# A change to a kernel

A Trainium2 kernel in raw Bass. Each change is traced through the code before it is run; then its result is given, and at the end why.

## The inputs

From the reference program:

~~~python
D_MODEL = 1024
BATCH = 1
SEQ = 1024
DEPTH = 1
S5_WIDTH = 512
S5_GROUP = 16
S5_GROUPS = S5_WIDTH // S5_GROUP
S5_STATE = 64
SGU_WIDTH = 512
SGU_HEADS = 4
SGU_HEAD_DIM = SGU_WIDTH // SGU_HEADS
SGU_CHUNK = 128
N_GROUPS = 4
EXPERTS_PER_GROUP = 8
N_EXPERTS = N_GROUPS * EXPERTS_PER_GROUP
TOP_K = 2
D_EXPERT = 512
MOE_BLOCK = 128
PLE_DIM = 256
IN_COLS = S5_WIDTH + 2 * SGU_WIDTH + 2 * D_MODEL
EPS = 1e-6
kernel_name = "hybrid_s5_sgu_hiermoe_ple"
~~~

The reference program's inputs, by name, type and shape:

~~~text
x: float32 [1, 1024, 1024]
p: float32 [1, 1, 1024, 256]
norm_mix: float32 [1, 1024]
w_in: float32 [1, 1024, 3584]
s5_a_re: float32 [1, 32, 64]
s5_a_im: float32 [1, 32, 64]
s5_log_dt: float32 [1, 32]
s5_b_re: float32 [1, 32, 64, 16]
s5_b_im: float32 [1, 32, 64, 16]
s5_c_re: float32 [1, 32, 16, 64]
s5_c_im: float32 [1, 32, 16, 64]
s5_d: float32 [1, 512]
w_glu: float32 [1, 512, 2048]
sgu_norm: float32 [1, 512]
sgu_w: float32 [1, 4, 128, 128]
sgu_b: float32 [1, 4, 128]
w_sgu_proj: float32 [1, 512, 1024]
w_out: float32 [1, 1024, 1024]
norm_ffn: float32 [1, 1024]
w_router_group: float32 [1, 1024, 4]
b_router_group: float32 [1, 4]
w_router_expert: float32 [1, 1024, 32]
b_router_expert: float32 [1, 32]
w_expert_gate: float32 [1, 32, 1024, 512]
w_expert_up: float32 [1, 32, 1024, 512]
w_expert_down: float32 [1, 32, 512, 1024]
norm_ple: float32 [1, 1024]
w_ple_gate: float32 [1, 1024, 1024]
w_ple_proj: float32 [1, 256, 1024]
norm_final: float32 [1024]
~~~

## The kernel

This version passes the check below. Parts that the changes do not touch are left out, as marked.

~~~python
import math
from contextlib import ExitStack
import concourse.bass as bass
from concourse import mybir
from concourse.alu_op_type import AluOpType as ALU
F32, F32R, I32, U32 = mybir.dt.float32, mybir.dt.float32r, mybir.dt.int32, mybir.dt.uint32
ACT = mybir.ActivationFunctionType
AX = mybir.AxisListType
P = 128
D = 1024
KD = D // P
SEQ = 1024
# ... lines 13 to 16 left out
FT = S5W // P
# ... lines 18 to 31 left out
class Counted:
    def __init__(self, eng, sem):
        self.eng, self.sem, self.base, self.n = eng, sem, 0, 0
# ... lines 35 to 37 left out
    def settle(self):
        self.eng.wait_ge(self.sem, self.base + self.n)
# ... lines 40 to 59 left out
def tile_pair_loop(eng, first, second, counted=None, per=0):
    first(0, 0)
    with eng.Fori(0, NT // 2 - 1) as i:
# ... lines 63 to 73 left out
def complex_product(eng, step, out_re, out_im, a_re, a_im, b_re, b_im, tmp0, tmp1):
    step.did(eng.tensor_tensor(tmp0, a_re, b_re, ALU.mult))
    step.did(eng.tensor_tensor(tmp1, a_im, b_im, ALU.mult))
    step.settle()
    step.did(eng.tensor_tensor(out_re, tmp0, tmp1, ALU.subtract))
    step.settle()
    step.did(eng.tensor_tensor(tmp0, a_re, b_im, ALU.mult))
    step.did(eng.tensor_tensor(tmp1, a_im, b_re, ALU.mult))
    step.settle()
    step.did(eng.tensor_tensor(out_im, tmp0, tmp1, ALU.add))
    step.settle()
def unit_length(eng, step, c, s, tmp0, tmp1):
    step.did(eng.tensor_tensor(tmp0, c, c, ALU.mult))
    step.did(eng.tensor_tensor(tmp1, s, s, ALU.mult))
    step.settle()
    step.did(eng.tensor_tensor(tmp0, tmp0, tmp1, ALU.add))
    step.settle()
    step.did(eng.tensor_scalar(tmp0, tmp0, -0.5, 1.5, ALU.mult, ALU.add))
    step.settle()
    step.did(eng.tensor_tensor(c, c, tmp0, ALU.mult))
    step.did(eng.tensor_tensor(s, s, tmp0, ALU.mult))
    step.settle()
def exponential(vec, step, out, x, t0, t1, t2, whole):
    def op(ins):
        step.did(ins)
        step.settle()
    op(vec.tensor_scalar(t0, x, -87.0, 88.0, ALU.max, ALU.min))
    op(vec.tensor_scalar(t1, t0, 1.0 / math.log(2.0), MAGIC, ALU.mult, ALU.add))
    op(vec.tensor_scalar(t1, t1, MAGIC, None, ALU.subtract))
    op(vec.scalar_tensor_tensor(t0, t1, -LN2HI, t0, ALU.mult, ALU.add))
    op(vec.scalar_tensor_tensor(t0, t1, -LN2LO, t0, ALU.mult, ALU.add))
    op(vec.tensor_scalar(t2, t0, 1.0 / math.factorial(7), None, ALU.mult))
    for k in range(6, 0, -1):
        op(vec.scalar_tensor_tensor(t2, t2, 1.0 / math.factorial(k), t0, ALU.add, ALU.mult))
    op(vec.tensor_scalar(t2, t2, 1.0, None, ALU.add))
    op(vec.tensor_scalar(whole, t1, 127.0, None, ALU.add))
    op(vec.tensor_scalar(whole, whole, 23, None, ALU.logical_shift_left))
    op(vec.tensor_tensor(out, t2, whole.bitcast(F32), ALU.mult))
def setup_block(nc, m, ins, dr):
    at, sem = m.at, m.sem
    xn_hi = at("xn_hi", [P, KD, SEQ], 0, F32R)
    xn_lo = at("xn_lo", [P, KD, SEQ], 32, F32R)
    e_re = at("e_re", [P, PAIRS, P], 64)
    e_im = at("e_im", [P, PAIRS, P], 72)
    o_re = at("o_re", [P, PAIRS, 9, GC], 80)
    o_im = at("o_im", [P, PAIRS, 9, GC], 89)
    w_re = at("w_re", [P, PAIRS, P], 98)
    w_im = at("w_im", [P, PAIRS, P], 106)
    ident = at("ident", [P, P], 207.25)
    mag8 = at("mag8", [P, PAIRS], 196.5)
    kpad = at("kpad", [GC, GROUPS, 15 * GC], 114)
    x = at("x_rows", [P, NT, D], 146)
    t9a = at("t9a", [P, PAIRS * 9 * GC], 178)
    t9b = at("t9b", [P, PAIRS * 9 * GC], 187)
    par = at("par", [P, P], 196.75)
    ldt = at("ldt", [P, 2], 197.25)
    par_t = at("par_t", [P, 96], 197.5)
    small = at("small", [P, 24, PAIRS], 198)
    whole = at("whole", [P, PAIRS], 199.5, I32)
    pw_re = at("pw_re", [P, PAIRS, 9], 200)
    pw_im = at("pw_im", [P, PAIRS, 9], 200.75)
    b_re = at("b_re", [P, PAIRS, GC], 201.5)
    b_im = at("b_im", [P, PAIRS, GC], 202.5)
    bb_re = at("bb_re", [P, PAIRS, GC], 203.5)
    bb_im = at("bb_im", [P, PAIRS, GC], 204.5)
    c_re = at("c_re", [P, PAIRS, GC], 205.5)
    ssq = at("ssq", [P, NT], 206.75)
    rstd = at("rstd", [P, NT], 206.875)
    gmix = at("gmix", [P, KD], 207)
    c_im = at("c_im", [P, PAIRS, GC], 144)
    zk = at("zk", [P, 4, PAIRS], 145)
    craw = at("craw", [P, 2, FT, 2, NS], 114)
    wt0 = at("wt0", [P, PAIRS, 64], 146)
    wt1 = at("wt1", [P, PAIRS, 64], 150)
    TILES = FT + 1
    columns = [f * P for f in range(FT)] + [2 * S5W]
    p_raw = at("a_p_raw", [P, TILES, KD, P], 122)
    p_hi, p_lo = at("a_p_hi", [P, 2, KD, P], 154, F32R), at("a_p_lo", [P, 2, KD, P], 162, F32R)
    p_out = at("a_p_out", [P, 2, SEQ], 170)
    s_const, s_par, s_b, s_c, s_x, s_g = (sem(f"a_{n}") for n in ("const", "par", "b", "c", "x", "g"))
    v_step, g_step, a_step = sem("a_v_step"), sem("a_g_step"), sem("a_a_step")
    s_cleared, s_par_in, s_par_t = sem("a_cleared"), sem("a_par_in"), sem("a_par_t")
    s_ct, s_phase, s_sin, s_ang = sem("a_ct"), sem("a_phase"), sem("a_sin"), sem("a_ang")
    s_e_made, s_et, s_et_copied = sem("a_e_made"), sem("a_et"), sem("a_et_copied")
    s_k_ready, s_k, s_k_copied, s_kd = sem("a_k_ready"), sem("a_k"), sem("a_k_copied"), sem("a_kd")
    s_sq, s_inv, s_xs, s_xt, s_hi, s_lo = (sem(f"a_{n}") for n in ("sq", "inv", "xs", "xt", "hi", "lo"))
# ... lines 160 to 165 stand in the diff
        block = local.enter_context(nc.Block())
        @block.sync
        def _(sp):
            xv = ins["x"][0].rearrange("(c p) d -> p c d", p=NT)
            for p in range(NT):
                sp.dma_start(x[:, p, :], xv[p]).then_inc(s_x, 16)
            sp.wait_ge(s_sq, 1)
            w_v = ins["w_in"][0].rearrange("(k p) c -> p k c", p=P)
            for f, col in enumerate(columns):
                sp.dma_start(p_raw[:, f, :, :], w_v[:, :, col:col + P]).then_inc(s_p_raw, 16)
            sp.wait_ge(s_powers, 1)
            for s in range(2):
                col = 2 * S5W + (s + 1) * P
                sp.dma_start(next_raw[:, s, :, :], w_v[:, :, col:col + P]).then_inc(s_next_raw[s], 16)
            sp.wait_ge(s_k_copied, GROUPS // 4)
            sp.dma_start(dr["kpad"], kpad[:, :, :]).then_inc(s_kd, 16)
            sp.wait_ge(s_kd, 16)
        @block.gpsimd
        def _(gp):
            step = Counted(gp, g_step)
            gp.memset(par[:, :], 0.0).then_inc(s_cleared, 1)
            step.did(gp.memset(ident[:, :], 0.0))
            step.settle()
            gp.affine_select(out=ident[:, :], in_=ident[:, :], compare_op=ALU.not_equal, fill=1.0, base=0,
                             pattern=[[-1, P]], channel_multiplier=1).then_inc(s_const, 1)
# ... lines 191 to 198 stand in the diff
                shape = [P, PAIRS, n]
                complex_product(gp, step, w_re[:, :, n:2 * n], w_im[:, :, n:2 * n],
                                w_re[:, :, 0:n], w_im[:, :, 0:n],
                                bc(zr.unsqueeze(2), shape), bc(zi.unsqueeze(2), shape),
                                wt0[:, :, 0:n], wt1[:, :, 0:n])
                if 2 * n < P:
# ... lines 205 to 210 stand in the diff
        @block.scalar
        def _(act):
            step = Counted(act, a_step)
            act.wait_ge(s_cleared, 1)
            pair_rows = lambda a: a[0].rearrange("(q h) n -> q (h n)", h=2)
            act.dma_start(par[0:16, :], pair_rows(ins["s5_a_re"])).then_inc(s_par, 16)
            act.dma_start(par[32:48, :], pair_rows(ins["s5_a_im"])).then_inc(s_par, 16)
            act.dma_start(ldt[64:80, :], ins["s5_log_dt"][0].rearrange("(q h) -> q h", h=2)).then_inc(s_par, 16)
            for i, name in enumerate(("s5_c_re", "s5_c_im")):
                for h in range(2):
                    act.dma_start(craw[:, i, :, h, :],
                                  ins[name][0].rearrange("(f g) c n -> (g c) f n", f=FT)).then_inc(s_c, 16)
            with nc.allow_non_contiguous_dma(reason="short vectors, channels across partitions"):
                act.dma_start(gmix[:, :], ins["norm_mix"][0].rearrange("(k p) -> p k", p=P)).then_inc(s_g, 16)
            act.dma_start(b_re[:, :, :], ins["s5_b_re"][0].rearrange("(q h) n c -> (h n) q c", h=2)).then_inc(s_b, 16)
            act.dma_start(b_im[:, :, :], ins["s5_b_im"][0].rearrange("(q h) n c -> (h n) q c", h=2)).then_inc(s_b, 16)
            for p in range(NT):
                if p == 0:
                    act.wait_ge(s_x, 16 * NT)
                step.did(act.activation(t9a[:, 0:D], x[:, p, :], ACT.Square, accum_out=ssq[:, p:p + 1]))
                step.settle()
            act.nop().then_inc(s_sq, 1)
            act.wait_ge(s_inv, 1)
            step.did(act.activation(rstd[:, :], rstd[:, :], ACT.Sqrt))
            step.settle()
            for p in range(NT):
                act.activation(x[:, p, :], x[:, p, :], ACT.Copy, scale=rstd[:, p:p + 1]).then_inc(s_xs, 1)
            act.wait_ge(s_g, 16)
            for n in range(2 * KD):
                k, half = n // 2, n % 2
                act.wait_ge(s_xt, n + 1)
                act.activation(xn_hi[:, k, half * HALF:(half + 1) * HALF], ps[:, n % 4, :], ACT.Copy,
                               scale=gmix[:, k:k + 1]).then_inc(s_hi, 1)
            act.wait_ge(s_ang, 1)
            step.did(act.activation(small[:, 2, :], small[:, 0, :], ACT.Sin))
            step.did(act.activation(small[:, 3, :], small[:, 1, :], ACT.Sin))
            step.settle()
            act.nop().then_inc(s_sin, 1)
            def weights_high(f):
                if f >= 2:
                    act.wait_ge(s_p_mm, 2 * f - 2)
                act.activation(p_hi[:, f % 2, :, :], p_raw[:, f, :, :], ACT.Copy).then_inc(s_p_hi, 1)
            act.wait_ge(s_xt, 2 * KD)
            act.wait_ge(s_p_raw, 16 * TILES)
            weights_high(0)
            weights_high(1)
            for f in range(TILES):
                if f >= 2:
                    act.wait_ge(s_p_out[f % 2], 16 * (f // 2))
                for half in range(2):
                    act.wait_ge(s_p_mm, 2 * f + half + 1)
                    act.activation(p_out[:, f % 2, half * HALF:(half + 1) * HALF], ps[:, P_BANK[f % 2] + half, :],
                                   ACT.Copy).then_inc(s_p_ev, 1)
                if f + 2 < TILES:
                    weights_high(f + 2)
                act.wait_ge(s_p_ev, 2 * f + 2)
                act.dma_start(dr["proj"][f * P:(f + 1) * P, :], p_out[:, f % 2, :]).then_inc(s_p_out[f % 2], 16)
            for s in range(2):
                act.wait_ge(s_p_out[s], 16 * ((TILES + 1 - s) // 2))
        @block.vector
        def _(vec):
            step = Counted(vec, v_step)
            def op(instruction):
                step.did(instruction)
                step.settle()
            tt, ts, stt = vec.tensor_tensor, vec.tensor_scalar, vec.scalar_tensor_tensor
            s = lambda i: small[:, i, :]
            vec.wait_ge(s_par, 48)
            op(vec.tensor_copy(par[64:80, :].rearrange("q (h n) -> q h n", h=2),
                               bc(ldt[64:80, :].unsqueeze(2), [16, 2, NS])))
            vec.nop().then_inc(s_par_in, 1)
            vec.wait_ge(s_par_t, 1)
            op(vec.tensor_copy(par_t[:, :], ps[:, 7, 0:96]))
            are, aim, ldt_t = par_t[:, 0:16], par_t[:, 32:48], par_t[:, 64:80]
            dt, mag, ang = s(4), s(5), s(6)
            exponential(vec, step, dt, ldt_t, s(10), s(11), s(12), whole[:, :])
            op(tt(s(13), are, dt, ALU.mult))
            exponential(vec, step, mag, s(13), s(10), s(11), s(12), whole[:, :])
            op(tt(ang, aim, dt, ALU.mult))
            op(ts(s(10), ang, 1.0 / (2.0 * math.pi), MAGIC, ALU.mult, ALU.add))
            op(ts(s(10), s(10), MAGIC, None, ALU.subtract))
            op(stt(s(0), s(10), -PI2A, ang, ALU.mult, ALU.add))
            op(stt(s(0), s(10), -PI2B, s(0), ALU.mult, ALU.add))
            op(stt(s(0), s(10), -PI2C, s(0), ALU.mult, ALU.add))
            op(ts(s(0), s(0), 3.1415925, -3.1415925, ALU.min, ALU.max))
            op(ts(s(1), s(0), 0.5, None, ALU.mult))
            vec.nop().then_inc(s_ang, 1)
            vec.wait_ge(s_sq, 1)
            op(ts(rstd[:, :], ssq[:, :], 1.0 / D, EPS, ALU.mult, ALU.add))
            vec.reciprocal(rstd[:, :], rstd[:, :]).then_inc(s_inv, 1)
            vec.wait_ge(s_ct, 1)
            for i, c in enumerate((c_re, c_im)):
                for h in range(2):
                    src = ps[64 * h:64 * h + 64, 5 + i, :].rearrange("n (q h c) -> n q h c", h=2, c=GC)[:, :, h, :]
                    op(vec.tensor_copy(c[64 * h:64 * h + 64, :, :], src))
            for n in range(2 * KD):
                k, half = n // 2, n % 2
                col = slice(half * HALF, (half + 1) * HALF)
# ... lines 309 to 319 stand in the diff
            op(ts(cs, s(10), -2.0, 1.0, ALU.mult, ALU.add))
            unit_length(vec, step, cs, sn, s(10), s(11))
            op(vec.memset(pw_re[:, :, 0:1], 1.0))
            op(vec.memset(pw_im[:, :, 0:1], 0.0))
            lb_re, lb_im = pw_re[:, :, 1], pw_im[:, :, 1]
            op(tt(lb_re, mag, cs, ALU.mult))
            op(tt(lb_im, mag, sn, ALU.mult))
            src_r, src_i = cs, sn
            for i, (dst_r, dst_i) in enumerate(((s(14), s(15)), (s(16), s(17)), (zk[:, 0, :], zk[:, 1, :]))):
                complex_product(vec, step, dst_r, dst_i, src_r, src_i, src_r, src_i, s(10), s(11))
                src_r, src_i = dst_r, dst_i
# ... lines 331 to 337 stand in the diff
                                pw_re[:, :, 1:n + 1], pw_im[:, :, 1:n + 1],
# ... lines 339 to 345 stand in the diff
            op(tt(s(10), s(10), s(11), ALU.add))
            op(vec.reciprocal(s(9), s(10)))
            op(tt(s(10), s(8), are, ALU.mult))
            op(tt(s(11), lb_im, aim, ALU.mult))
            op(tt(s(10), s(10), s(11), ALU.add))
            op(tt(s(18), s(10), s(9), ALU.mult))
            op(tt(s(10), lb_im, are, ALU.mult))
# ... lines 353 to 365 stand in the diff
                pr, pi = bc(pw_re[:, q, :].unsqueeze(3), shape), bc(pw_im[:, q, :].unsqueeze(3), shape)
                cr, ci = bc(c_re[:, q, :].unsqueeze(2), shape), bc(c_im[:, q, :].unsqueeze(2), shape)
                view = lambda t: t[:, 0:PAIRS // 2 * 9 * GC].rearrange("p (q k c) -> p q k c", k=9, c=GC)
                complex_product(vec, step, o_re[:, q, :, :], o_im[:, q, :, :], pr, pi, cr, ci, view(t9a), view(t9b))
                op(ts(o_im[:, q, :, :], o_im[:, q, :, :], -1.0, None, ALU.mult))
                vec.nop().then_inc(s_k_ready, 1)
            shape = [P, PAIRS, NT, GC]
            pr, pi = (bc(w[:, :, 0:NT].unsqueeze(3), shape) for w in (pw_re, pw_im))
            br, bi = bc(bb_re[:, :, :].unsqueeze(2), shape), bc(bb_im[:, :, :].unsqueeze(2), shape)
            view = lambda t: t[:, 0:PAIRS * P].rearrange("p (q k c) -> p q k c", k=NT, c=GC)
# ... lines 376 to 381 stand in the diff
                a, h = n // 2, n % 2
                vec.wait_ge(s_k, n + 1)
                vec.tensor_copy(kpad_v[:, 4 * a:4 * a + 4, h, 7 * GC:],
                                ps[0:GC, 4 + n % 2, :].rearrange("c (g w) -> c g w", g=4)).then_inc(s_k_copied, 1)
            for n in range(2 * PAIRS // 4):
                vec.wait_ge(s_et, n + 1)
                e = (e_re, e_im)[n // (PAIRS // 4)]
                q = n % (PAIRS // 4) * 4
                vec.tensor_copy(e[:, q:q + 4, :], ps[:, n % 2, :].rearrange("p (q c) -> p q c", q=4)).then_inc(s_et_copied, 1)
        @block.tensor
        def _(pe):
            pe.wait_ge(s_const, 1)
            pe.wait_ge(s_par_in, 1)
            pe.transpose(ps[:, 7, 0:96], par[0:96, :], ident[0:96, 0:96]).then_inc(s_par_t, 1)
            pe.wait_ge(s_c, 64)
            for i in range(2):
                for f in range(FT):
                    last = pe.transpose(ps[:, 5 + i, f * P:(f + 1) * P],
                                        craw[:, i, f, :, :].rearrange("p h n -> p (h n)"), ident[:, :])
            last.then_inc(s_ct, 1)
            pe.wait_ge(s_xs, NT)
            for n in range(2 * KD):
                k, half = n // 2, n % 2
                if n >= 4:
                    pe.wait_ge(s_lo, n - 3)
                for j in range(4):
                    last = pe.transpose(ps[:, n % 4, j * P:(j + 1) * P],
                                        x[:, half * 4 + j, k * P:(k + 1) * P], ident[:, :])
                last.then_inc(s_xt, 1)
            pe.wait_ge(s_lo, 2 * KD)
            def project(f):
                pe.wait_ge(s_p_lo, f + 1)
                for half in range(2):
                    col = slice(half * HALF, (half + 1) * HALF)
                    if f >= 2:
                        pe.wait_ge(s_p_ev, 2 * f + half - 3)
                    bank = ps[:, P_BANK[f % 2] + half, :]
                    for k in range(KD):
                        pe.matmul(bank, p_hi[:, f % 2, k, :], xn_hi[:, k, col], start=k == 0, stop=False)
                        pe.matmul(bank, p_hi[:, f % 2, k, :], xn_lo[:, k, col], start=False, stop=False)
                        last = pe.matmul(bank, p_lo[:, f % 2, k, :], xn_hi[:, k, col], start=False, stop=k == KD - 1)
                    last.then_inc(s_p_mm, 1)
            project(0)
            project(1)
            project(2)
            project(3)
            project(4)
            for n in range(GROUPS // 4):
                h = n % 2
                pe.wait_ge(s_k_ready, 1 if n < GROUPS // 8 else 2)
                if n >= 2:
                    pe.wait_ge(s_k_copied, n - 1)
                for j in range(4):
                    q, rows = n // 2 * 4 + j, slice(64 * h, 64 * h + 64)
                    dst = ps[0:GC, 4 + n % 2, j * P:(j + 1) * P]
                    taps = [o[rows, q, 0:NT, :].rearrange("p k c -> p (k c)") for o in (o_re, o_im)]
                    pe.matmul(dst, bb_re[rows, q, :], taps[0], start=True, stop=False)
                    last = pe.matmul(dst, bb_im[rows, q, :], taps[1], start=False, stop=True)
                last.then_inc(s_k, 1)
            pe.wait_ge(s_e_made, 1)
            for n in range(2 * PAIRS // 4):
                e = (e_re, e_im)[n // (PAIRS // 4)]
                if n >= 2:
                    pe.wait_ge(s_et_copied, n - 1)
                for j in range(4):
                    last = pe.transpose(ps[:, n % 2, j * P:(j + 1) * P], e[:, n % (PAIRS // 4) * 4 + j, :], ident[:, :])
                last.then_inc(s_et, 1)
    return dict(xn_hi=xn_hi, xn_lo=xn_lo, e_re=e_re, e_im=e_im, o_re=o_re, o_im=o_im, w_re=w_re, w_im=w_im,
                ident=ident, mag8=mag8, next_raw=next_raw, s_next_raw=s_next_raw)
def project_block(nc, m, ins, dr, t):
    at, sem = m.at, m.sem
    xn_hi, xn_lo, w_re, w_im, mag8 = t["xn_hi"], t["xn_lo"], t["w_re"], t["w_im"], t["mag8"]
    e_re, e_im, o_re, o_im = t["e_re"], t["e_im"], t["o_re"], t["o_im"]
    toep = at("toep", [P, GROUPS, P], 64)
    u = at("s5_in", [P, GROUPS, P], 114)
    h_re = at("h_re", [P, PAIRS, P], 130)
    h_im = at("h_im", [P, PAIRS, P], 138)
    raw, s_raw = t["next_raw"], t["s_next_raw"]
    w_hi = at("p_w_hi", [P, 2, KD, P], 154, F32R)
    w_lo = at("p_w_lo", [P, 2, KD, P], 162, F32R)
# ... lines 462 to 476 left out
    with ExitStack() as local:
# ... lines 478 to 500 left out
        def _(gp):
            for i in range(TURNS):
                for s in range(2):
                    gp.wait_ge(s_hi, i * 2 + (s + 1))
                    gp.tensor_tensor(w_lo[:, s, :, :], raw[:, s, :, :], w_hi[:, s, :, :].bitcast(F32),
                                     ALU.subtract).then_inc(s_split, 1)
# ... lines 507 to 522 left out
                for half in range(2):
                    act.wait_ge(s_acc, i * 4 + (2 * s + half + 1))
                    target = u_first if 2 * i + s == FT - 1 else out[:, s, :]
                    act.activation(target[:, half * HALF:(half + 1) * HALF], ps[:, 2 * s + half, :],
                                   ACT.Copy).then_inc(s_acc_free, 1)
                if 2 * i + s == FT - 1:
                    return
                act.wait_ge(s_acc_free, i * 4 + (4 + 2 * s + 2))
                rows = S5W + (i * 2 + s + 1) * P
                act.dma_start(dr["proj"][rows:rows + P, :], out[:, s, :]).then_inc(s_stored[s], 16)
            high(0, 0, first=True)
            high(0, 1, first=True)
            for i in range(TURNS - 1):
                for s in range(2):
                    evacuate(i, s)
                    high(i + 1, s)
            for s in range(2):
                evacuate(TURNS - 1, s)
        @block.vector
        def _(vec):
            step = Counted(vec, v_step)
            step.did(vec.memset(h_re[:, :, 0:1], 0.0))
            step.did(vec.memset(h_im[:, :, 0:1], 0.0))
            t0, t1, f_re, f_im = (tmp[:, i, :, :] for i in range(4))
            def product(out, a, b, c, d, op, x, y):
                step.did(vec.tensor_tensor(x, a, b, ALU.mult))
                step.did(vec.tensor_tensor(y, c, d, ALU.mult))
                step.settle()
                step.did(vec.tensor_tensor(out, x, y, op))
                step.settle()
            for a in range(PAIRS // 4):
                wr, wi = quad(w_re, a), quad(w_im, a)
                er, ei = (ps[:, 4 + 2 * (a % 2) + i, :].rearrange("p (q k) -> p q k", q=4) for i in range(2))
                vec.wait_ge(s_e, a + 1)
                product(f_re, er, wr, ei, wi, ALU.add, t0, t1)
                product(f_im, ei, wr, er, wi, ALU.subtract, t0, t1)
                vec.nop().then_inc(s_e_read, 1)
                for g, f in ((t0, f_re), (t1, f_im)):
                    for j in range(4):
                        decay = bc(mag8[:, 4 * a + j:4 * a + j + 1], [P, P])
                        step.did(vec.tensor_tensor_scan(g[:, j, :], decay, f[:, j, :], 0.0, ALU.mult, ALU.add))
                step.settle()
                cut, late = slice(0, P - 1), slice(1, P)
                g_re, g_im, wr, wi = t0[:, :, cut], t1[:, :, cut], wr[:, :, cut], wi[:, :, cut]
                x, y = f_re[:, :, cut], f_im[:, :, cut]
                product(quad(h_re, a)[:, :, late], g_re, wr, g_im, wi, ALU.subtract, x, y)
                product(quad(h_im, a)[:, :, late], g_re, wi, g_im, wr, ALU.add, x, y)
                vec.nop().then_inc(s_h, 1)
            u_v = u[:, :, :].rearrange("p (q h) k -> p q h k", h=2)
            for n in range(GROUPS // 4):
                vec.wait_ge(s_y, n + 1)
                vec.tensor_copy(u_v[:, n // 2 * 4:n // 2 * 4 + 4, n % 2, :],
                                ps[:, 4 + n % 4, :].rearrange("p (q k) -> p q k", q=4)).then_inc(s_y_out, 1)
        @block.tensor
        def _(pe):
            pe.nop().then_inc(s_acc_free, 4)
            def tile(i, s):
                pe.wait_ge(s_split, i * 2 + (s + 1))
                for half in range(2):
                    col = slice(half * HALF, (half + 1) * HALF)
                    pe.wait_ge(s_acc_free, i * 4 + (2 * s + half + 1))
                    bank = ps[:, 2 * s + half, :]
                    for k in range(KD):
                        pe.matmul(bank, w_hi[:, s, k, :], xn_hi[:, k, col], start=k == 0, stop=False)
                        pe.matmul(bank, w_hi[:, s, k, :], xn_lo[:, k, col], start=False, stop=False)
                        last = pe.matmul(bank, w_lo[:, s, k, :], xn_hi[:, k, col], start=False, stop=k == KD - 1)
                    last.then_inc(s_acc, 1)
            def state_inputs(a):
                if a >= 2:
                    pe.wait_ge(s_e_read, a - 1)
                for i, e in enumerate((e_re, e_im)):
                    for j in range(4):
                        for h in range(2):
                            q, rows = 4 * a + j, slice(64 * h, 64 * h + 64)
                            last = pe.matmul(ps[rows, 4 + 2 * (a % 2) + i, j * P:(j + 1) * P], e[:, q, rows],
                                             u[:, 2 * q + h, :], start=True, stop=True)
                last.then_inc(s_e, 1)
            tile(0, 0)
            pe.wait_ge(s_u, 16 * NT)
            state_inputs(0)
# ... lines 603 to 610 stand in the diff
            for n in range(GROUPS // 4):
                h = n % 2
                rows = slice(64 * h, 64 * h + 64)
                if n >= 4:
                    pe.wait_ge(s_y_out, n - 3)
                for j in range(4):
                    q = n // 2 * 4 + j
                    bank = ps[:, 4 + n % 4, j * P:(j + 1) * P]
                    pe.matmul(bank, toep[:, 2 * q + h, :], u[:, 2 * q + h, :], start=True, stop=False)
                    for o, hs in ((o_re, h_re), (o_im, h_im)):
                        last = pe.matmul(bank, o[rows, q, 1:9, :].rearrange("p k c -> p (k c)"), hs[rows, q, :],
                                         start=False, stop=hs is h_im)
                last.then_inc(s_y, 1)
    return dict(v=v, u_first=u_first, bn=bn, nw=nw, dskip=dskip, s_v=s_v, s_small=s_small)
def gating_block(nc, m, ins, dr, t):
    at, sem = m.at, m.sem
    ident = t["ident"]
    y_hi, y_lo = at("y_hi", [P, FT, SEQ], 64, F32R), at("y_lo", [P, FT, SEQ], 80, F32R)
    us_hi, us_lo = at("us_hi", [P, FT, SEQ], 96, F32R), at("us_lo", [P, FT, SEQ], 112, F32R)
    v, bn, nw, dskip, s_v, s_small = (t[n] for n in ("v", "bn", "nw", "dskip", "s_v", "s_small"))
    u = at("u_cm", [P, HEADS, SEQ], 128)
    yc, xs = at("y_conv", [P, FT, SEQ], 80), at("x_s5", [P, FT, SEQ], 64)
    v_tm = at("v_tm", [P, NT, HEADS, P], 162)
    wn, wp, ws_t = at("ws_rows", [P, HEADS, P], 144), at("ws_perm", [P, HEADS, P], 178), at("ws_t", [P, HEADS, P], 180)
    vst, vh = at("v_slice", [P, 2, HEADS, P], 182), at("v_norm", [P, 2, HEADS, P], 186)
    bp = at("b_perm", [P, HEADS, P], 192)
    xn_hi, xn_lo = t["xn_hi"], t["xn_lo"]
    u_raw = at("u_raw", [P, FT, KD, P], 96)
    FIRST = 2
    uw_hi, uw_lo = at("u_w_hi", [P, 2, KD, P], 112, F32R), at("u_w_lo", [P, 2, KD, P], 120, F32R)
    U_BANK = 6
    s_u_hi, s_u_lo, s_u_mm = sem("c_u_hi"), sem("c_u_lo"), sem("c_u_mm")
    tmp = at("c_tmp", [P, 4, HEADS * P], 197)
    ssq = at("c_ssq", [P, NT, HEADS], 205.25)
    rstd = at("c_rstd", [P, NT, HEADS], 205.5)
    s_u = [sem(f"c_u{f}") for f in range(FT)]
    s_w, s_yc, s_masked, s_wp, s_wt, s_t, s_g, s_y_hi, s_y, s_gu, s_vst, s_vt, s_sq, s_v_done, \
        s_inv, s_rstd, s_vh, s_mix, s_us, v_step, g_step = (sem(f"c_{n}") for n in (
            "w", "yc", "masked", "wp", "wt", "t", "g", "y_hi", "y", "gu", "vst", "vt", "sq",
            "v_done", "inv", "rstd", "vh", "mix", "us", "v_step", "g_step"))
    Y_POOL = 2
    chunk = lambda cm, k: cm[:, :, :].rearrange("c h (p j) -> c h p j", p=NT)[:, :, :, bass.ds(k * SC, SC)]
    phased = lambda ap: ap.rearrange("c h (p j) -> c h p j", p=NT)
    permuted = lambda ap: ap.rearrange("a h (c p) -> a h p c", p=NT)
    with ExitStack() as local:
        ps = local.enter_context(nc.psum_tensor("c_ps", [P, 8, HALF], F32))
        block = local.enter_context(nc.Block())
        @block.sync
        def _(sp):
            rows = lambda ap: ap.rearrange("(f p) s -> p f s", p=P)
            sp.dma_start(wn[:, :, :], ins["sgu_w"][0].rearrange("h t s -> t h s")).then_inc(s_w, 16)
            for f in range(1, FT):
                sp.dma_start(u_raw[:, f, :, :], ins["w_in"][0].rearrange("(k p) c -> p k c", p=P)
                             [:, :, S5W + f * P:S5W + (f + 1) * P]).then_inc(s_u[f], 16)
            sp.dma_start(yc[:, :, :], rows(dr["y"])).then_inc(s_yc, 16)
            sp.dma_start(xs[:, :, :], rows(dr["proj"][0:S5W, :])).then_inc(s_yc, 16)
        @block.gpsimd
        def _(gp):
            gp.wait_ge(s_w, 16)
            gp.affine_select(out=wn[:, :, :], in_=wn[:, :, :], compare_op=ALU.is_ge, fill=0.0, base=0,
                             pattern=[[0, HEADS], [-1, P]], channel_multiplier=1).then_inc(s_masked, 1)
            for f in range(1, FT):
                gp.wait_ge(s_u_hi, f)
                gp.tensor_tensor(uw_lo[:, f % 2, :, :], u_raw[:, f, :, :], uw_hi[:, f % 2, :, :].bitcast(F32),
                                 ALU.subtract).then_inc(s_u_lo, 1)
            step = Counted(gp, g_step)
            gp.wait_ge(s_small, 48)
            gp.wait_ge(s_gu, FIRST)
            gp.wait_ge(s_rstd, 1)
            with gp.Fori(0, NT // 2) as i:
                step.loop_body(i, 2)
                for s in range(2):
                    k = i * 2 + s
                    gp.wait_ge(s_mix, i * 2 + (s + 1))
                    step.did(gp.tensor_tensor(vh[:, s, :, :], v_tm[:, k, :, :],
                                              bc(rstd[:, k, :].unsqueeze(2), [P, HEADS, P]), ALU.mult))
                    step.settle()
                    gp.tensor_tensor(vh[:, s, :, :], vh[:, s, :, :], nw[:, :, :], ALU.mult).then_inc(s_vh, 1)
            step.loop_end(NT // 2)
            for f in range(Y_POOL):
                gp.wait_ge(s_y_hi, f + 1)
                gp.tensor_tensor(y_lo[:, f, :], yc[:, f, :], y_hi[:, f, :].bitcast(F32), ALU.subtract).then_inc(s_y, 1)
# ... lines 693 to 731 left out
        def _(vec):
# ... lines 733 to 755 left out
            with vec.Fori(0, NT // 2) as i:
                step.loop_body(i, 2 * 3)
                for s in range(2):
# ... lines 759 to 768 left out
                    vec.tensor_tensor(chunk(us_lo, k), phased(full), chunk(us_hi, k).bitcast(F32),
                                      ALU.subtract).then_inc(s_us, 1)
            step.loop_end(NT // 2)
            for f in range(Y_POOL, FT):
                vec.wait_ge(s_y_hi, f + 1)
                vec.tensor_tensor(y_lo[:, f, :], yc[:, f, :], y_hi[:, f, :].bitcast(F32), ALU.subtract).then_inc(s_y, 1)
# ... lines 775 to 817 left out
def merge_block(nc, m, ins, dr, t):
# ... lines 819 to 846 left out
    with ExitStack() as local:
# ... lines 848 to 883 left out
        def _(gp):
            gp.memset(zero[:, :], 0.0).then_inc(s_zero, 1)
            with gp.Fori(0, KD) as i:
                for r, j in enumerate(ORDER):
                    sl = slice(START[j], START[j] + DEPTH[j])
                    gp.wait_ge(s_hi, i * 5 + (r + 1))
                    gp.tensor_tensor(w_lo[:, sl, :], raw[:, sl, :], w_hi[:, sl, :].bitcast(F32),
                                     ALU.subtract).then_inc(s_split, 1)
            for k in range(WO_POOL):
                gp.wait_ge(s_wo_hi, k + 1)
                gp.tensor_tensor(wo_lo[:, k, :], wo_raw[:, k, :], wo_hi[:, k, :].bitcast(F32), ALU.subtract).then_inc(s_wo_lo, 1)
# ... lines 895 to 924 left out
        def _(vec):
# ... lines 926 to 950 left out
            for k in range(WO_POOL, KD):
                vec.wait_ge(s_wo_hi, k + 1)
                vec.tensor_tensor(wo_lo[:, k, :], wo_raw[:, k, :], wo_hi[:, k, :].bitcast(F32), ALU.subtract).then_inc(s_wo_lo, 1)
# ... lines 954 to 982 left out
def mixer_out_block(nc, m, ins, dr, t):
# ... lines 984 to 997 left out
    s_x, s_par, s_mg_hi, s_mg_split, s_mm, s_h, s_inv, s_rstd, s_xt, s_xtt, s_ev, s_rt, \
# ... lines 999 to 1003 left out
    with ExitStack() as local:
# ... lines 1005 to 1007 left out
        def _(sp):
# ... lines 1009 to 1013 left out
            def store(n, s):
                sp.wait_ge(s_xt, n + 1)
# ... lines 1016 to 1037 left out
        def _(gp):
            gp.nop().then_inc(s_mg_split, 2)
            with gp.Fori(0, NT // 2) as i:
                for s in range(2):
                    gp.wait_ge(s_mg_hi, i * 2 + (s + 1))
                    gp.tensor_tensor(mg_lo[:, s, :, :], mg[:, s, :, :], mg_hi[:, s, :, :].bitcast(F32),
                                     ALU.subtract).then_inc(s_mg_split, 1)
# ... lines 1045 to 1075 left out
        def _(vec):
# ... lines 1077 to 1081 left out
            def residual_and_norm(n, s):
# ... lines 1083 to 1096 left out
                vec.scalar_tensor_tensor(xt[:, s, :], row, rstd[:, one], g[:, :], ALU.mult, ALU.mult).then_inc(s_xt, 1)
# ... lines 1098 to 1103 left out
        def _(pe):
# ... lines 1105 to 1119 left out
            def transposes(n, s):
                pe.wait_ge(s_xt, n + 1)
# ... lines 1122 to 1150 left out
def routing_block(nc, m, ins, dr, t):
# ... lines 1152 to 1172 left out
    both, before, pos = (new(n, [P, NT, EXPERTS]) for n in ("both", "before", "pos"))
# ... lines 1174 to 1183 left out
    with ExitStack() as local:
# ... lines 1185 to 1210 left out
        def _(vec):
# ... lines 1212 to 1227 left out
            tt(g4a[:, :, :], gl, wide(a[:, :], NGRP), ALU.subtract).then_inc(s_e1, 1)
# ... lines 1229 to 1243 left out
            tt(c[:, :], gsum[:, :], a[:, :], ALU.subtract).then_inc(s_e2, 1)
# ... lines 1245 to 1264 left out
            op(tt(start[:, :], incl[:, :], extra[:, :], ALU.subtract))
# ... lines 1266 to 1277 left out
            op(tt(blk[:, :], blk[:, :], ek[:, :], ALU.subtract))
# ... lines 1279 to 1309 left out
def expert_block(nc, m, ins, dr, t):
# ... lines 1311 to 1325 left out
    (s_gu_hi, s_gu_lo, s_gu_used, s_dn_hi, s_dn_lo, s_dn_used, s_xg, s_xt, s_xt_hi, s_xt_lo, s_sig, s_t,
# ... lines 1327 to 1332 left out
    def load(eng, j, expert):
# ... lines 1334 to 1337 left out
        eng.dma_start(raw[:, j, :].rearrange("p (k f) -> p k f", k=w),
                      src[bass.ds(expert, 1), :, n, :].rearrange("o p k f -> (o p) k f")).then_inc(s_raw[j], 16)
    def load_gate_up(eng, e, expert):
        for j in range(4):
            eng.wait_ge(s_gu_lo, e * 8 + (-4 if j < 2 else 0))
            load(eng, j, expert)
    def load_down(eng, e, expert):
        for j in (4, 5):
            eng.wait_ge(s_dn_lo, e * 4 + (2 if j == 4 else 4))
            load(eng, j, expert)
    def store(eng, e):
        eng.wait_ge(s_y, e + 2)
        eng.dma_start(dr["yr"][bass.ds(e * BLK, BLK), :], y[:, :]).then_inc(s_y_out, 16)
    def overflow(eng, body):
        n_over = eng.value_load(over_n[0:1, 0:1], min_val=0, max_val=OVER)
        with eng.Fori(0, OVER) as b:
            with eng.If(n_over > b):
                body(b)
    with ExitStack() as local:
# ... lines 1357 to 1375 left out
        def _(gp):
            def gather(e):
                gp.wait_ge(s_xt, e + 1)
# ... lines 1379 to 1389 left out
        def _(act):
# ... lines 1391 to 1404 left out
            def x_high(e):
                act.wait_ge(s_xt, e + 2)
# ... lines 1407 to 1455 left out
        def _(vec):
            vec.nop().then_inc(s_dn_lo, 4)
            vec.nop().then_inc(s_hid, 1)
            def gu_low(e, k):
                vec.wait_ge(s_gu_hi, e * 8 + (k + 1))
                vec.tensor_tensor(gu_lo[:, k % GU, :, :], gate_up(k), gu_hi[:, k % GU, :, :].bitcast(F32),
                                  ALU.subtract).then_inc(s_gu_lo, 1)
            def dn_low(e, k):
                vec.wait_ge(s_dn_hi, e * 4 + (k + 1))
                vec.tensor_tensor(dn_lo[:, k, :, :], down(k), dn_hi[:, k, :, :].bitcast(F32), ALU.subtract).then_inc(s_dn_lo, 1)
# ... lines 1466 to 1470 left out
            def x_low(e):
                vec.wait_ge(s_xt_hi, e + 1)
                vec.tensor_tensor(xt_lo[:, :, :].rearrange("p (b k) c -> p b (k c)", b=2), ps[:, XT:XT + 2, :],
                                  xt_hi[:, :, :].rearrange("p (b k) c -> p b (k c)", b=2).bitcast(F32),
                                  ALU.subtract).then_inc(s_xt_lo, 1)
            def h_low(e):
                vec.wait_ge(s_ht_hi, e + 1)
                vec.tensor_tensor(ht_lo[:, :, :].rearrange("p k c -> p (k c)"), ps[:, HT, :],
                                  ht_hi[:, :, :].rearrange("p k c -> p (k c)").bitcast(F32), ALU.subtract).then_inc(s_ht_lo, 1)
# ... lines 1480 to 1511 left out
        def _(pe):
            pe.nop().then_inc(s_gu_used, 4)
            pe.nop().then_inc(s_dn_used, 4)
            pe.nop().then_inc(s_xt, 1)
            pe.nop().then_inc(s_y, 1)
            def x_transposes(e):
# ... lines 1518 to 1520 left out
                last.then_inc(s_xt, 1)
# ... lines 1522 to 1571 left out
def output_block(nc, m, ins, dr, t, out):
# ... lines 1573 to 1586 left out
    pt_hi, pt_lo = at("p_hi", [P, 2, KP, P], 178, F32R), at("p_lo", [P, 2, KP, P], 180, F32R)
# ... lines 1588 to 1596 left out
    (s_par, s_raw, s_whi, s_wsplit, s_y1, s_y2, s_h1, s_inv, s_rstd, s_xn, s_xt, s_x_hi, s_x_lo, s_mm,
# ... lines 1598 to 1600 left out
    with ExitStack() as local:
# ... lines 1602 to 1628 left out
        def _(gp):
            def split():
                for k in ON_POOL:
                    gp.wait_ge(s_whi, k + 1)
                    gp.tensor_tensor(w_lo[k], raw[k], w_hi[k].bitcast(F32), ALU.subtract).then_inc(s_wsplit, 1)
# ... lines 1634 to 1642 left out
        def _(act):
# ... lines 1644 to 1652 left out
            def norm(n, s):
# ... lines 1654 to 1657 left out
                act.wait_ge(s_xt, n + 1)
# ... lines 1659 to 1674 left out
        def _(vec):
# ... lines 1676 to 1679 left out
            def split(slices):
                for k in slices:
                    if k not in ON_POOL:
                        vec.wait_ge(s_whi, k + 1)
                        vec.tensor_tensor(w_lo[k], raw[k], w_hi[k].bitcast(F32), ALU.subtract).then_inc(s_wsplit, 1)
# ... lines 1685 to 1692 left out
            def combine(n, s):
# ... lines 1694 to 1707 left out
                step.did(vec.tensor_tensor(xt_lo[:, s, :, :].rearrange("p (b k) c -> p b (k c)", b=2), ps[:, XT:XT + 2, :],
                                  xt_hi[:, s, :, :].rearrange("p (b k) c -> p b (k c)", b=2).bitcast(F32), ALU.subtract))
                step.settle()
                vec.tensor_tensor(pt_lo[:, s, :, :], ps[:, PT, 0:KP * P].rearrange("p (k c) -> p k c", k=KP),
                                  pt_hi[:, s, :, :].bitcast(F32), ALU.subtract).then_inc(s_x_lo, 1)
# ... lines 1713 to 1728 left out
        def _(pe):
            pe.nop().then_inc(s_mm, 4)
            def transposes(n, s):
# ... lines 1732 to 1738 left out
                last.then_inc(s_xt, 1)
# ... lines 1740 to 1792 left out
~~~

## The check

Each version is built for the chip and then run in the instruction-level simulator with its race detector on. The run must end, and the outputs must be finite and agree with the reference within bounds. A version can fail by a data race, a semaphore race, a deadlock, NaN or inf, wrong values, a read of memory that it has not written, or a refusal by the build. The simulator fills memory that was never written with NaN and refuses most reads of bytes that still belong to an earlier tile.

## Change 1, to the kernel above

~~~diff
--- before.py
+++ after.py
@@ -160,6 +160,10 @@
     s_p_raw, s_p_hi, s_p_lo, s_p_mm, s_p_ev = (sem(f"a_p_{n}") for n in ("raw", "hi", "lo", "mm", "ev"))
     s_p_out = [sem(f"a_p_out{s}") for s in range(2)]
     next_raw, s_next_raw, s_powers = at("p_raw", [P, 2, KD, P], 146), [sem(f"b_raw{s}") for s in range(2)], sem("a_powers")
+    def weights_low(eng, f):
+        eng.wait_ge(s_p_hi, f + 1)
+        eng.tensor_tensor(p_lo[:, f % 2, :, :], p_raw[:, f, :, :], p_hi[:, f % 2, :, :].bitcast(F32),
+                          ALU.subtract).then_inc(s_p_lo, 1)
     P_BANK = (2, 6)
     with ExitStack() as local:
         ps = local.enter_context(nc.psum_tensor("a_ps", [P, 8, HALF], F32))
@@ -191,8 +195,10 @@
             step.did(gp.memset(w_re[:, :, 0:1], 1.0))
             step.did(gp.memset(w_im[:, :, 0:1], 0.0))
             step.settle()
+            gp.wait_ge(s_xt, 2 * KD)
+            gp.wait_ge(s_p_lo, 1)
+            weights_low(gp, 1)
             gp.wait_ge(s_phase, 1)
-            gp.wait_ge(s_xt, 2 * KD)
             zr, zi, z2r, z2i = zk[:, 0, :], zk[:, 1, :], zk[:, 2, :], zk[:, 3, :]
             n = 1
             while n < P:
@@ -205,6 +211,8 @@
                     complex_product(gp, step, z2r, z2i, zr, zi, zr, zi, wt0[:, :, 0], wt1[:, :, 0])
                     unit_length(gp, step, z2r, z2i, wt0[:, :, 0], wt1[:, :, 0])
                     zr, zi, z2r, z2i = z2r, z2i, zr, zi
+                if n in (4, 16, 32):
+                    weights_low(gp, {4: 2, 16: 3, 32: 4}[n])
                 n *= 2
             step.settle()
             gp.nop().then_inc(s_powers, 1)
@@ -309,11 +317,8 @@
                 vec.wait_ge(s_hi, n + 1)
                 stt(xn_lo[:, k, col], ps[:, n % 4, :], gmix[:, k:k + 1], xn_hi[:, k, col].bitcast(F32),
                     ALU.mult, ALU.subtract).then_inc(s_lo, 1)
-            def weights_low(f):
-                vec.wait_ge(s_p_hi, f + 1)
-                tt(p_lo[:, f % 2, :, :], p_raw[:, f, :, :], p_hi[:, f % 2, :, :].bitcast(F32), ALU.subtract).then_inc(s_p_lo, 1)
             vec.wait_ge(s_xt, 2 * KD)
-            weights_low(0)
+            weights_low(vec, 0)
             vec.wait_ge(s_sin, 1)
             cs, sn = s(7), s(2)
             op(tt(s(10), s(3), s(3), ALU.mult))
@@ -331,7 +336,6 @@
                 op(tt(mag8[:, :], mag if i == 0 else mag8[:, :], mag if i == 0 else mag8[:, :], ALU.mult))
             unit_length(vec, step, src_r, src_i, s(10), s(11))
             vec.nop().then_inc(s_phase, 1)
-            weights_low(1)
             for n in (1, 2, 4):
                 shape = [P, PAIRS, n]
                 complex_product(vec, step, pw_re[:, :, n + 1:2 * n + 1], pw_im[:, :, n + 1:2 * n + 1],
@@ -339,7 +343,6 @@
                                 bc(pw_re[:, :, n:n + 1], shape), bc(pw_im[:, :, n:n + 1], shape),
                                 t9a[:, 0:PAIRS * n].rearrange("p (q n) -> p q n", n=n),
                                 t9b[:, 0:PAIRS * n].rearrange("p (q n) -> p q n", n=n))
-            weights_low(2)
             op(ts(s(8), lb_re, -1.0, None, ALU.add))
             op(tt(s(10), are, are, ALU.mult))
             op(tt(s(11), aim, aim, ALU.mult))
@@ -353,13 +356,11 @@
             op(tt(s(11), s(8), aim, ALU.mult))
             op(tt(s(10), s(10), s(11), ALU.subtract))
             op(tt(s(19), s(10), s(9), ALU.mult))
-            weights_low(3)
             vec.wait_ge(s_b, 32)
             shape = [P, PAIRS, GC]
             view = lambda t: t[:, 0:PAIRS * GC].rearrange("p (q c) -> p q c", c=GC)
             complex_product(vec, step, bb_re[:, :, :], bb_im[:, :, :], b_re[:, :, :], b_im[:, :, :],
                             bc(s(18).unsqueeze(2), shape), bc(s(19).unsqueeze(2), shape), view(t9a), view(t9b))
-            weights_low(4)
             shape = [P, PAIRS // 2, 9, GC]
             for part in range(2):
                 q = slice(part * PAIRS // 2, (part + 1) * PAIRS // 2)
@@ -376,6 +377,7 @@
             e4 = lambda t: t[:, :, :].rearrange("p q (k c) -> p q k c", c=GC)
             complex_product(vec, step, e4(e_re), e4(e_im), pr, pi, br, bi, view(t9a), view(t9b))
             vec.nop().then_inc(s_e_made, 1)
+            vec.wait_ge(s_p_lo, TILES)
             op(vec.memset(kpad[:, :, 0:7 * GC], 0.0))
             kpad_v = kpad[:, :, :].rearrange("c (q h) w -> c q h w", h=2)
             for n in range(GROUPS // 4):
@@ -603,8 +605,8 @@
             state_inputs(1)
             tile(0, 1)
             state_inputs(2)
+            state_inputs(3)
             tile(1, 0)
-            state_inputs(3)
             tile(1, 1)
             pe.wait_ge(s_toep, 16 * NT)
             pe.wait_ge(s_h, PAIRS // 4)
~~~

### Trace

1. The diff, in order.
 - Setup: `weights_low(eng, f)` becomes a shared helper over `p_raw`, `p_hi`, `p_lo`, `s_p_hi`, `s_p_lo`.
 - gpsimd: waits `s_xt` at 2*KD, then `s_p_lo` at 1, runs slice 1, and only then waits `s_phase`.
 - gpsimd power loop: slices 2, 3, 4 after the trips n = 4, 16, 32.
 - vector: keeps slice 0 and loses slices 1 to 4.
 - vector: gains `vec.wait_ge(s_p_lo, TILES)` before the `kpad` memset.
 - project_block, tensor: `state_inputs(3)` moves ahead of `tile(1, 0)`, touching PSUM banks 6 and 7, `s_e`, `s_e_read`.

2. Names and legality. The helper stands after `s_p_hi`, `s_p_lo` and the three buffers are made, and both callers pass an engine. All its operands are in SBUF, so the GpSimd ban on PSUM in the Trainium skill's "PSUM — Partial Sum Buffer" is not touched. The form, an F32 subtract with `.bitcast(F32)` and an F32R output, is also what `gp.tensor_tensor(w_lo...)` does in project_block with the same shapes. `TILES` is 5 and in scope.

3. Does every slice run exactly once? The loop `while n < P` takes n = 1, 2, 4, 8, 16, 32, 64. The new `if` is at the level of `n *= 2`, outside `if 2 * n < P`. It fires at 4, 16 and 32, for slices 2, 3, 4. Slice 1 precedes the loop and slice 0 is on vector. `s_p_lo` ends at 5.

4. Can two engines incrementing `s_p_lo` satisfy a wait with the wrong increment? Vector makes the first increment. gpsimd executes `gp.wait_ge(s_p_lo, 1)` before its own first one, so value 1 always means slice 0. Slice 2 waits `s_p_hi` at 3. The scalar engine reaches that only after `s_p_mm` at 2, from project(0); its wait `s_p_ev` and the work of slice 1 are separate.
 Slices 1 and 2 are both on gpsimd; could slice 2's increment come first? The eight cores need not stay in step, but an instruction completes when all eight are done, and each core takes them in sequence. Between them are also several `step.settle()` calls. Slice 3 waits `s_p_hi` at 4, made after `s_p_mm` at 4, and project(1) waits `s_p_lo` at 2. The values stay unambiguous.

5. Reuse of `p_lo` and `p_hi` (two halves each). Slice 2 writes `p_lo[0]`, read by project(0). `weights_high(2)` waits `s_p_mm` at 2*2-2 = 2, both halves of project(0); slice 2 waits `s_p_hi` at 3, which follows. Slice 4 (last): `weights_high(4)` waits `s_p_mm` at 6, the end of project(2), and slice 4 waits `s_p_hi` at 5. In the other direction `weights_high(3)` overwrites `p_hi[1]`, which gpsimd reads in slice 1: it waits `s_p_mm` at 4, project(1) had waited `s_p_lo` at 2, and that is gpsimd's read finished. Ordered both ways.

6. First touch by gpsimd of bytes once owned by `x_rows` (146 to 178 KiB). `p_lo` is at 162 to 170, `wt0` at 146 to 150, `wt1` at 150 to 154. The wait `s_xt` at 16 still precedes all of them; it follows the scaling via `s_xs` and all transposes. `p_raw` (122 to 142) is filled by DMA; scalar waits `16 * TILES` before `weights_high(0)`, and `s_p_hi` at 2 carries that to gpsimd. Written before read.

7. `kpad` is 32*240*4 = 30720 bytes, 114 to 144 KiB, on top of `p_raw`. Vector's memset and later copies were formerly behind its own slice 4. Does gpsimd's read now race with them? `vec.wait_ge(s_p_lo, TILES)` needs all five increments, so all five reads of `p_raw` by gpsimd and vector are complete; scalar's reads are complete too, since slice 4 waited `s_p_hi` at 5. The other vector writes between the removed calls and this wait go to `pw`, `small`, `bb`, `o`, `e`, `t9a`, `t9b`: 64 to 98, 178 to 196, 198 and up. None meets 122 to 170.

8. PSUM protection lost with vector's slices? project(1) writes banks 6 and 7, which vector read for `c_im` and `par_t`. Those reads were settled before the `s_lo` increments, and tensor waits `s_lo` at 16 before project(0). This order did not depend on the removed calls.

9. Cycle check.
 - gpsimd slice 1 needs vector slice 0 and `s_p_hi` at 2; `weights_high(0)` and `(1)` wait on no matmul.
 - `s_phase` comes from vector, which by then waits on `s_sin`, not on gpsimd.
 - Slice 2 needs project(0), which needs `s_p_lo` at 1. Slice 3 needs project(1), which needs 2. Slice 4 needs project(2), which needs 3 and `s_p_ev` at 1 and 2.
 - Scalar at f = 2 waits `s_p_out[0]` at 16, its own earlier store.
 - Vector's new wait for 5 follows `s_k_ready` and `s_e_made`, so tensor is not starved; tensor gets to `s_k` after project(4), which needs 5.
 - sync waits `s_powers`, now later, but no gpsimd step needs a later sync DMA.
 The graph has no loop.

10. `next_raw` is loaded at 146 to 154 after `s_powers`. The final `step.settle()` covers the `wt0` and `wt1` uses. The uncounted slices touch 122 to 142 and 154 to 170, outside that range, so no count is missing. gpsimd's `z` and `w` inputs are still behind `s_phase`.

11. project_block. `state_inputs(3)` waits `s_e_read` at 2 and writes banks 6 and 7, last used by a = 1. Vector signals 2 after its settled a = 1 products, and needs only `s_e` at 2, already issued. `tile(1, 0)` uses banks 0 and 1 and waits `s_split` at 3 and `s_acc_free` at 5, with unchanged sources. Could `toep` (64 to 80), which overlays `e_re` and `e_im`, be loaded too early? Its wait is in left-out lines; but the reads of `e` now stand earlier in tensor's order, so a wait on `s_e` or on a tile's `s_acc` is at least as strong as before. Vector's a = 3 work writes `h_re`, `h_im` within 130 to 146 and `tmp`, which a = 0 already writes. `s_h` reaches 4 sooner; the output loop still waits for it.

12. Values: the same subtraction in fp32 on another engine, and the same matmuls; accumulation groups keep their start flags and order within each bank. Nothing numeric moves.

13. Weighing. No fault survives on the printed lines. The riskiest new access is vector's `kpad` write over `p_raw` while gpsimd may still read it, closed by `vec.wait_ge(s_p_lo, TILES)`; next is the two-engine `s_p_lo`, closed by `gp.wait_ge(s_p_lo, 1)`. The residual doubt lies in project_block's omitted waits. The forecast is a pass.

Verdict before the run: it passes the check (chance of passing: 93 in 100).

### Result

The version passed the check.

## Why change 1 passed

A near version failed with a data race:

~~~text
RaceCondition: Single-core race (core 0)
WRITE(kpad_59) without proper synchronization with prior op READ(a_p_raw_83) which is Pool instruction #11, but this WRITE is only synchronized with Pool instructions through #8.
Prior Instruction I-125 :  PL TensorTensor wait:S[a_p_hi]>=2 out=[dt.float32r@a_p_lo_85_set+1024:[[2048, 128], [1, 1024]]] in=[dt.float32@a_p_raw_83_set+1024:[[5120, 128], [1, 1024]], dt.float32@a_p_hi_84_set+1024:[[2048, 128], [1, 1024]]] op=AluOpType.subtract  update:S[a_p_lo]++1
Current Instruction I-764 : DVE Memset out=[dt.float32@kpad_59_set:[[7680, 16], [240, 32], [1, 112]]] mode=Const constant=0  update:S[a_v_step]++1
~~~

From that version to this one:

~~~diff
--- before.py
+++ after.py
@@ -378,4 +378,5 @@
             complex_product(vec, step, e4(e_re), e4(e_im), pr, pi, br, bi, view(t9a), view(t9b))
             vec.nop().then_inc(s_e_made, 1)
+            vec.wait_ge(s_p_lo, TILES)
             op(vec.memset(kpad[:, :, 0:7 * GC], 0.0))
             kpad_v = kpad[:, :, :].rearrange("c (q h) w -> c q h w", h=2)
@@ -605,6 +606,6 @@
             tile(0, 1)
             state_inputs(2)
+            state_inputs(3)
             tile(1, 0)
-            state_inputs(3)
             tile(1, 1)
             pe.wait_ge(s_toep, 16 * NT)
~~~

The easiest place to break was the reuse of `p_raw`. It occupies 122 to 142 KiB and `kpad` occupies 114 to 144 KiB, so `op(vec.memset(kpad[:, :, 0:7 * GC], 0.0))` would overwrite parts of any slice not yet split. Before the change, vector made all five reads itself, ahead of that memset and with its own `step.settle()` waits in between. Its slice 4 also waited for `s_p_hi` at 5, which covered the scalar engine's reads.

The change gives slices 1 to 4 to gpsimd. Vector's next wait that implies they are done is `vec.wait_ge(s_k, n + 1)`, reached through project(4), and it stands after the memset. The added `vec.wait_ge(s_p_lo, TILES)` closes the gap. Five increments exist, one per slice, each made at completion, so 5 means every read of `p_raw` has ended.

The near version lacks that line. Its message pairs Pool instruction I-125, which waits for `a_p_hi` at 2 and reads `a_p_raw` at offset 1024 (slice 1, 126 to 130 KiB), with the DVE memset I-764 of `kpad`, ordered only with Pool instructions through #8. The rule, from the message, is that a write must be synchronized with the prior read of the same bytes. The wait cannot deadlock, because `s_k_ready` and `s_e_made` are raised before it and no gpsimd slice needs anything vector does later.

The trace in hindsight. The forecast was right. Step 7 decided it: it found `kpad` lying over `p_raw` and named `vec.wait_ge(s_p_lo, TILES)`, which the near version's race confirms. Step 9 closed the deadlock that this wait could have caused, and step 4 the two-engine use of `s_p_lo`. Step 11 rested on left-out lines for the `toep` load. The pass settles that doubt, and the residual doubt of step 13, for the simulator only; chip behaviour was not run.

To carry over. When reads of a buffer move from one engine to another, find the next write to overlapping bytes on the old engine. Check that a wait placed before it counts every moved read, because the old engine's waits on its own later instructions no longer cover them.
